# A change to a kernel

A Trainium2 kernel in raw Bass. Each change is traced through the code before it is run; then its result is given, and at the end why.

## The inputs

From the reference program:

~~~python
D_MODEL = 1024
BATCH = 1
SEQ = 512
DEPTH = 1
DEC_BATCH = 8
DEC_SEQ = 8
PAST_LEN = 1024
PAGE_SIZE = 128
POOL_WIDTH = D_MODEL // 2
POOL_WINDOWS = (2, 4, 8, 16)
POOL_GROUPS = len(POOL_WINDOWS)
POOL_GROUP_WIDTH = POOL_WIDTH // POOL_GROUPS
POOL_STATE = max(POOL_WINDOWS) - 1
HEAD_DIM = 64
N_HEADS = (D_MODEL - POOL_WIDTH) // HEAD_DIM
N_KV = 2
REP = N_HEADS // N_KV
NSA_WIDTH = N_HEADS * HEAD_DIM
KV_WIDTH = N_KV * HEAD_DIM
L_CMP = 32
STRIDE = 16
L_SEL = 64
TOP_N = 16
WINDOW = 512
N_BUCKETS = 32
MAX_DIST = 128
D_FF = ((8 * D_MODEL // 3 + 127) // 128) * 128
IN_WIDTH = POOL_WIDTH + NSA_WIDTH + 6 * KV_WIDTH + 3 * N_HEADS
ALPHA = (2.0 * DEPTH) ** 0.25
BETA = (8.0 * DEPTH) ** -0.25
Q_BLOCK = 64
LN_EPS = 1e-5
NEG = -1e30
kernel_name = "hymba_pool_nsa_macaron_decode_step"
~~~

The reference program's inputs, by name, type and shape:

~~~text
x_prompt: float32 [1, 512, 1024]
x_sample: float32 [8, 8, 1024]
c_prompt: float32 [1, 1024]
c_sample: float32 [8, 1024]
cache_k_cmp: float32 [1, 80, 128, 2, 64]
cache_v_cmp: float32 [1, 80, 128, 2, 64]
cache_k_slc: float32 [1, 80, 128, 2, 64]
cache_v_slc: float32 [1, 80, 128, 2, 64]
page_table: int32 [8, 8]
state_k_win: float32 [1, 8, 512, 2, 64]
state_v_win: float32 [1, 8, 512, 2, 64]
state_pool: float32 [1, 8, 15, 512]
w_ada: float32 [1, 1024, 9216]
b_ada: float32 [1, 9216]
ln_gain: float32 [1, 3, 1024]
ln_bias: float32 [1, 3, 1024]
w_ffn1_in: float32 [1, 1024, 5632]
w_ffn1_out: float32 [1, 2816, 1024]
w_ffn2_in: float32 [1, 1024, 5632]
w_ffn2_out: float32 [1, 2816, 1024]
w_in: float32 [1, 1024, 1816]
w_phi_k1: float32 [1, 2048, 64]
w_phi_k2: float32 [1, 64, 64]
w_phi_v1: float32 [1, 2048, 64]
w_phi_v2: float32 [1, 64, 64]
cmp_pos: float32 [1, 32, 64]
w_pool: float32 [1, 4, 128, 128]
pool_scale: float32 [1, 512]
w_out: float32 [1, 1024, 1024]
rel_bias: float32 [8, 32]
~~~

## The kernel

This version passes the check below. Parts that the changes do not touch are left out, as marked.

~~~python
from contextlib import ExitStack
import numpy as np
import concourse.bass as bass
from concourse import mybir
F32 = mybir.dt.float32
F32R = mybir.dt.float32r
I32 = mybir.dt.int32
ALU = mybir.AluOpType
ACT = mybir.ActivationFunctionType
AX = mybir.AxisListType
P = 128
D = 1024
KT = D // P
TP = 512
NB = 8
NI = 8
TS = NB * NI
T = TP + TS
HT = T // 2
NC = 1 + NB
TT, NT = 96, T // 96
FF = 2816
FT = FF // P
NH, NG, REP, DH = 8, 2, 4, 64
PAST, PAGE = 1024, 128
NPG = PAST // PAGE
WIN = 512
LC, STR = 32, 16
CP = (TP - LC) // STR + 1
# ... lines 30 to 43 left out
WCH = KT * P
OUTK = (8, 7, 7)
# ... lines 46 to 48 left out
CH0, SL0 = {}, {}
_c, _s = 0, [0, 0]
for _n, _k, _a, _b in PHASES:
    CH0[_n], SL0[_n] = _c, tuple(_s)
    _c, _s = _c + _k, [_s[0] + _a, _s[1] + _b]
NCHUNK = _c
PV_BADA, PV_G, PV_B, PV_PS = 0, 72, 96, 120
PV_N = 124
SHIFT = (0, 24, 48)
SCALE = (8, 32, 56)
GATE = (16, 40, 64)
ACOL = 256
ADA_PRE, ADA_IN, ADA_OUT = 8, FT, 36 - 8 - FT
# ... lines 62 to 67 left out
def build(nc, x_prompt, x_sample, c_prompt, c_sample, cache_k_cmp, cache_v_cmp, cache_k_slc, cache_v_slc,
# ... lines 69 to 73 left out
    ds = bass.ds
    with ExitStack() as ctx:
        def sb(name, shape, dt=F32, where=ctx):
            return where.enter_context(nc.sbuf_tensor(name, shape, dt))
        def sem(name):
            return ctx.enter_context(nc.semaphore(name))
        XT = sb("XT", [P, KT, T])
        RAW = sb("RAW", [P, 2, WCH])
        WH = sb("WH", [P, 2, WCH], F32R)
        WL = sb("WL", [P, 2, WCH], F32R)
        AW = sb("AW", [P, 2, WCH])
        ADA = sb("ADA", [P, 72, NC])
        PV = sb("PV", [P, PV_N])
        CT = sb("CT", [P, KT, 32])
        SEL = sb("SEL", [P, NC])
        IDN = sb("IDN", [P, P])
        ONE = sb("ONE", [P, P])
        EPSC = sb("EPSC", [P, 1])
        IX = sb("IX", [1, NB * NPG], I32)
        T2 = sb("T2", [P, 2, T])
        RSUM = sb("RSUM", [P, P])
        COV = sb("COV", [P, NBLK])
        JV = sb("JV", [P, NBLK - 3])
        RCN = sb("RCN", [P, PST])
# ... lines 98 to 103 stand in the diff
        HH = sb("HH", [P, FT, T], F32R, over)
        HL = sb("HL", [P, FT, T], F32R, over)
        over.close()
        AR2N, AR1N = 2 * KT * T, 2 * FT * T
        AR2 = sb("AR2", [P, AR2N])
        AR1 = sb("AR1", [P, AR1N])
        def carve(ar, size, sizes):
            at, out = 0, {}
            for name, n in sizes:
                out[name] = ar[:, at:at + n]
                at += n
# ... lines 115 to 123 stand in the diff
        BTD = nc.dram_tensor("bt_dram", [NH, BTW], F32, kind="Internal").ap()
        BWD = nc.dram_tensor("bw_dram", [NH, BWW], F32, kind="Internal").ap()
        raw_full = [sem("raw_full0"), sem("raw_full1")]
# ... lines 127 to 129 left out
        slot_free = [sem("slot_free0"), sem("slot_free1")]
        ada_full = [sem("ada_full0"), sem("ada_full1")]
        apre_full = [sem(f"apre_full{n}") for n in range(ADA_PRE)]
        ada_mm = sem("ada_mm")
        ada_s = sem("ada_s")
        ada_sum = sem("ada_sum")
        hh_done = sem("hh_done")
        hl_done = sem("hl_done")
        consts = sem("consts")
# ... lines 139 to 145 left out
        ct_ready = sem("ct_ready")
        pv_t = sem("pv_t")
        x_t = sem("x_t")
# ... lines 149 to 151 left out
        stat_in, stat_mm = sem("stat_in"), sem("stat_mm")
        PIVOT_SUM, PIVOT, Z_SUM, Z_LAST, MEAN, RSTD = (lambda i, q=q: 6 * i + q + 1 for q in range(6))
        PIVOT_MM, PIVOT_BC, PART_MM, ZLAST_MM, SQLAST_MM, MEAN_BC, RSTD_BC = (lambda i, q=q: 7 * i + q + 1 for q in range(7))
        dev_ready = sem("dev_ready")
# ... lines 156 to 163 stand in the diff
        us_ready = sem("us_ready")
        xn_read = sem("xn_read")
        uh_done = sem("uh_done")
        u_split = sem("u_split")
        y_t = [sem("y_t0"), sem("y_t1")]
        y_a, y_d = sem("y_a"), sem("y_d")
        y_out = sem("y_out")
        YN = AR1[:, 0:5 * D].rearrange("p (t n) -> p t n", t=5)
        def y_bank(t, half):
            return ((0, 1, 2, 3, 2), (6, 7, 0, 1, 3))[half][t]
        def y_evac(eng, t, half):
            n = P if t < 4 else TS
            eng.wait_ge(y_t[half], t + 1)
            dst, src = YN[0:n, t, half * 512:half * 512 + 512], ps[0:n, y_bank(t, half), :]
            if eng is nc.scalar:
                nc.scalar.activation(dst, src, ACT.Copy).then_inc(y_a, 1)
            else:
                nc.vector.tensor_copy(dst, src).then_inc(y_d, 1)
        def psv(s):
            return ps[:, 2 * s:2 * s + 2, 0:HT]
        def tok2(ap):
            return ap.rearrange("p (h t) -> p h t", h=2)
        def tile_at(tensor, m):
            return tensor[:, ds(m, 1), :].rearrange("p a (h t) -> p (a h) t", h=2)
        def load_chunk(sp, n, slot, parts):
            sp.wait_ge(split_done, n + 1)
            for dst, src in parts:
                sp.dma_start(dst, src).then_inc(raw_full[slot], 16)
# ... lines 192 to 194 left out
        for ph, k, _a2, _b2 in PHASES:
# ... lines 196 to 199 left out
        def landed(ph, slot, k):
            return RF0[ph][slot] + 16 * DMAS[ph] * (k + 1)
        def hi(act, n, slot, full):
            act.wait_ge(raw_full[slot], full)
            act.wait_ge(chunk_mm, n + 1)
            nc.scalar.activation(WH[:, slot, :], RAW[:, slot, :], ACT.Copy).then_inc(hi_done, 1)
        def lo(dve, n, slot):
# ... lines 207 to 220 stand in the diff
                                                  R[:, k, h * HT:(h + 1) * HT], start=(k == 0 and q == 0),
# ... lines 222 to 227 stand in the diff
                if hook is not None and k == 6:
                    hook()
                if made is not None:
                    pe.wait_ge(u_split, made + k + 1)
                for q, (W, R) in enumerate(((WH, RH), (WH, RL), (WL, RH))):
# ... lines 233 to 245 left out
        def split_args(ph, j, it=None, per=0):
            n = CH0[ph] + j
            slot = n % 2
            k = (j - (slot - CH0[ph]) % 2) // 2
            full = landed(ph, slot, k)
            if it is not None:
                n = n + it * per
                full = full + it * (16 * DMAS[ph] * (per // 2))
            return n, slot, full
        AFTER = ("ffn1_in", "w_in", "ffn2_in")
        UCNT = (0, 1, 3)
        def mod_dve(m, i):
            buf = T2[:, m % 2, :]
            if m >= 2:
                nc.vector.wait_ge(u_split, KT * UCNT[i] + m - 1)
# ... lines 261 to 264 left out
            sc = ADA[:, SCALE[i] + m, 1:NC].unsqueeze(2).to_broadcast([P, NB, NI])
# ... lines 266 to 268 left out
            nc.vector.tensor_tensor(us, us, sh, ALU.add).then_inc(u32_ready, 1)
        def mod_lo(dve, m, i):
            dve.wait_ge(uh_done, KT * UCNT[i] + m + 1)
            nc.vector.tensor_tensor(UL[:, m, :], T2[:, m % 2, :], UH[:, m, :].bitcast(F32),
                                    ALU.subtract).then_inc(u_split, 1)
        def mod_hi(act, m, i):
            act.wait_ge(u32_ready, KT * i + m + 1)
            nc.scalar.activation(UH[:, m, :], T2[:, m % 2, :], ACT.Copy).then_inc(uh_done, 1)
        SQA = AR2[:, 0:KT * T].rearrange("p (m t) -> p m t", m=KT)
        SQB = AR1[:, AR1N - KT * T:AR1N].rearrange("p (m t) -> p m t", m=KT)
# ... lines 279 to 285 stand in the diff
                                      start=True, stop=True)
# ... lines 287 to 294 stand in the diff
            token_sums(RS, 4, 0).then_inc(stat_mm, 1)
        def pivot_spread(pe, i):
            pe.wait_ge(stat_in, PIVOT(i))
            token_spread(PIV, 6).then_inc(stat_mm, 1)
        def part_sums(pe, i):
            pe.wait_ge(stat_in, Z_SUM(i))
            token_sums(RS, 4, 0)
        def ln_pe(pe, i):
            pe.wait_ge(sq_summed, i + 1)
            token_sums(SQS[i][:, 0, :], 4, NT).then_inc(stat_mm, 1)
            pe.wait_ge(stat_in, Z_LAST(i))
            token_sums(XT[:, KT - 1, :], 5, 0).then_inc(stat_mm, 1)
            pe.wait_ge(slot_free[0], SL0[f"ln{i}"][0] + 1)
            pe.wait_ge(sq_ready, KT * (i + 1))
            token_sums(SQS[i][:, KT - 1, :], 0, 0).then_inc(stat_mm, 1)
            pe.wait_ge(stat_in, MEAN(i))
            token_spread(MUS, 6).then_inc(stat_mm, 1)
            pe.wait_ge(stat_in, RSTD(i))
            token_spread(RSV, 4).then_inc(stat_mm, 1)
        def pivot_dve(dve, i, tiles):
            dve.wait_ge(stat_mm, PIVOT_MM(i))
            nc.vector.tensor_scalar(PIV, ps[0:TT, 4, 0:NT], 1.0 / (tiles * P), None, ALU.mult).then_inc(stat_in, 1)
        def deviations(dve, i, m0, m1):
            dve.wait_ge(stat_mm, PIVOT_BC(i))
            for m in range(m0, m1):
                nc.vector.tensor_tensor(tok2(SQS[i][:, m, :]), tok2(XT[:, m, :]), BMU, ALU.subtract).then_inc(dev_ready, 1)
        def squares(act, i, m0, m1):
            for m in range(m0, m1):
                act.wait_ge(dev_ready, KT * i + m + 1)
                nc.scalar.activation(SQS[i][:, m, :], SQS[i][:, m, :], ACT.Square).then_inc(sq_ready, 1)
# ... lines 325 to 338 left out
        def ln_dve(dve, i, mod):
            dve.wait_ge(stat_mm, PART_MM(i))
            nc.vector.tensor_scalar(STT[:, NT:3 * NT], ps[0:TT, 4, 0:2 * NT], 1.0 / D, None, ALU.mult)
            nc.vector.drain()
            dve.wait_ge(stat_mm, ZLAST_MM(i))
            nc.vector.scalar_tensor_tensor(out=MUS, in0=ps[0:TT, 5, 0:NT], scalar=1.0 / D, in1=ZA,
                                           op0=ALU.mult, op1=ALU.add).then_inc(stat_in, 1)
# ... lines 346 to 350 left out
            nc.vector.tensor_tensor(REST, QA, REST, ALU.subtract)
            nc.vector.drain()
            dve.wait_ge(stat_mm, SQLAST_MM(i))
            nc.vector.scalar_tensor_tensor(out=VAR, in0=ps[0:TT, 0, 0:NT], scalar=1.0 / D, in1=REST,
                                           op0=ALU.mult, op1=ALU.add).then_inc(var_ready, 1)
            nc.vector.drain()
# ... lines 357 to 391 stand in the diff
                    nc.scalar.activation(XT[:, m, :], XT[:, m, :], ACT.Identity,
                                         bias=PV[:, PV_B + 8 * i + m:PV_B + 8 * i + m + 1],
                                         scale=PV[:, PV_G + 8 * i + m:PV_G + 8 * i + m + 1]).then_inc(ln_out, 1)
# ... lines 395 to 398 left out
                if m >= 2:
                    act.wait_ge(u_split, KT * UCNT[mod] + m - 1)
                nc.scalar.activation(T2[:, m % 2, 0:TP], XT[:, m, 0:TP], ACT.Identity, bias=ADA[:, SHIFT[mod] + m, 0:1],
                                     scale=ADA[:, SCALE[mod] + m, 0:1]).then_inc(xn_read, 1)
                act.wait_ge(us_ready, KT * (mod - 1) + m + 1)
                act.wait_ge(xn_read, KT * (mod - 1) + m + 1)
                nc.scalar.activation(UH[:, m, :], T2[:, m % 2, :], ACT.Copy).then_inc(uh_done, 1)
        def ln_pool(pool, i, mod):
            sq = SQS[i]
            for m in range(1, KT - 1):
                pool.wait_ge(sq_ready, KT * i + m + 1)
# ... lines 410 to 417 stand in the diff
                    pool.wait_ge(u_split, KT * UCNT[mod] + m - 1)
                xs = XT[:, m, TP:T].rearrange("p (b t) -> p b t", b=NB)
                us = T2[:, m % 2, TP:T].rearrange("p (b t) -> p b t", b=NB)
                sc = ADA[:, SCALE[mod] + m, 1:NC].unsqueeze(2).to_broadcast([P, NB, NI])
                sh = ADA[:, SHIFT[mod] + m, 1:NC].unsqueeze(2).to_broadcast([P, NB, NI])
# ... lines 423 to 436 stand in the diff
                                            PV[:, PV_B + 8 * i + m:PV_B + 8 * i + m + 1], ALU.mult, ALU.add).then_inc(ln_out, 1)
        def residual(dve, m, s, gate, count):
            dve.wait_ge(chunk_mm, count)
            g = ADA[:, ds(m + GATE[gate], 1), :]
            buf = T2[:, 0, :]
            nc.vector.tensor_tensor(buf[:, 0:HT].unsqueeze(1), ps[:, 2 * s:2 * s + 1, 0:HT],
                                    g[:, :, 0:1].to_broadcast([P, 1, HT]), ALU.mult)
            nc.vector.tensor_tensor(buf[:, HT:TP].unsqueeze(1), ps[:, 2 * s + 1:2 * s + 2, 0:TP - HT],
                                    g[:, :, 0:1].to_broadcast([P, 1, TP - HT]), ALU.mult)
            nc.vector.tensor_tensor(buf[:, TP:T].rearrange("p (b t) -> p b t", b=NB),
                                    ps[:, 2 * s + 1, TP - HT:HT].rearrange("p (b t) -> p b t", b=NB),
                                    g[:, 0, 1:NC].unsqueeze(2).to_broadcast([P, NB, NI]),
                                    ALU.mult).then_inc(slot_free[s], 1)
# ... lines 450 to 453 left out
            nc.vector.tensor_tensor(RS[:, :].unsqueeze(1), RS[:, :].unsqueeze(1), XT[:, ds(m, 1), :], ALU.add)
        def ffn_pe(pe, i):
            a, b = f"ffn{i}_in", f"ffn{i}_out"
            def in_body(it, first):
                for j in range(4):
                    s = j % 2
# ... lines 460 to 471 stand in the diff
                in_body(it, False)
            if i == 1:
                ada_add(pe, ADA_PRE + ADA_IN - 1, 1, 4, 2 * ADA_IN * NC)
            pe.wait_ge(hl_done, FT * i + 1)
            def out_body(it, ada):
                for s in range(2):
                    pe.wait_ge(slot_free[s], SL0[b][s] + 1 + it)
                    k0 = 0
                    n = it * 2 + (s + ADA_PRE + ADA_IN)
                    for c, nk in enumerate(OUTK):
# ... lines 482 to 489 stand in the diff
            with pe.Fori(0, KT // 2 - 1) as it:
                out_body(it, i == 1)
            it = KT // 2 - 1
            for s in range(2):
                pe.wait_ge(slot_free[s], SL0[b][s] + 1 + it)
                k0 = 0
                for c, nk in enumerate(OUTK):
                    j = 3 * s + c
                    product(pe, CH0[b] + it * 6 + j, (CH0[b] + j) % 2, s, k0, nk, HH, HL, c == 0, c == 2)
                    k0 += nk
                    if j == 0:
                        pivot_sums(pe, 2 * i - 2)
                    elif j == 1:
                        pivot_spread(pe, 2 * i - 2)
                    elif j == 4:
# ... lines 505 to 512 stand in the diff
            for j in range(4):
                q = 4 * (FT // 2 - 1) + j
                ph, k = next_chunk(a, q)
                in_act(act, i, a, FT // 2 - 1, j, split_args(ph, k))
            assert ADA_OUT // 2 == KT // 2 - 1
            with act.Fori(0, KT // 2 - 1) as it:
# ... lines 519 to 530 left out
        def in_act(act, i, a, it, j, nxt):
            if nxt:
                hi(act, *nxt)
            if i == 1 and j == 2:
                ada_copy(act, it * 2 + ADA_PRE, 0, 1)
            f = it * 2 + j // 2
            if j % 2 == 0:
                act.wait_ge(chunk_mm, CH0[a] + it * 4 + (j + 3))
                nc.scalar.activation(tok2(MU[:, :]), psv(0), ACT.Silu).then_inc(slot_free[0], 1)
            else:
                act.wait_ge(slot_free[1], SL0[a][1] + 2 + it * 2 + j // 2)
                nc.scalar.activation(HH[:, ds(f, 1), :], T2[:, 0, :].unsqueeze(1), ACT.Copy).then_inc(hh_done, 1)
            if i == 1 and j == 3:
                ada_copy(act, it * 2 + (ADA_PRE + 1), 1, 1)
# ... lines 545 to 556 left out
        def ffn_dve(dve, i):
# ... lines 558 to 586 left out
            for j in range(6):
# ... lines 588 to 594 left out
                elif j == 2:
                    deviations(dve, q, 0, 4)
                    residual(dve, KT - 2, 0, 0 if i == 1 else 2, CH0[b] + it * 6 + (2 + 3))
                    nc.vector.drain()
                    dve.sem_inc(stat_in, 1)
                elif j == 3:
                    deviations(dve, q, 4, KT - 1)
# ... lines 602 to 619 stand in the diff
                    c = j % 3
                    k0, nk = sum(OUTK[:c]), OUTK[c]
# ... lines 622 to 629 stand in the diff
            with sp.Fori(ADA_OUT // 2 if i == 1 else 0, KT // 2) as it:
                out_body(it, False)
        wav = w_ada[0].rearrange("(k p) n -> p k n", p=P)
        def ada_load(sp, n, half):
            sp.wait_ge(ada_mm, n * 2 + (half + 1))
            sp.dma_start(AW[:, half, :].rearrange("p (k n) -> p k n", k=4),
                         wav[:, 4 * half:4 * half + 4, ds(n * ACOL, ACOL)]).then_inc(ada_full[half], 16)
        def ada_part(pe, n, odd, half, pre=None):
            if half == 0:
                pe.wait_ge(ada_s, n + 1)
            if pre is None:
                pe.wait_ge(ada_full[half], (n - ADA_PRE) * 16 + 16)
                src = AW[:, half, :]
            else:
                pe.wait_ge(apre_full[n], 16)
                src = pre[:, half * 4 * ACOL:(half + 1) * 4 * ACOL]
            for k in range(4):
                mm = nc.tensor.matmul(ps[32 * k:32 * k + 32, 6 + odd, 0:ACOL], CT[:, 4 * half + k, :],
# ... lines 648 to 663 stand in the diff
                                    PV[:, dst:dst + n].unsqueeze(2).to_broadcast([P, n, NC]), ALU.add)
            nc.vector.drain()
        def ada_fold(i):
            g = PV[:, PV_G + 8 * (i - 1):PV_G + 8 * i].unsqueeze(2).to_broadcast([P, KT, NC])
            b = PV[:, PV_B + 8 * (i - 1):PV_B + 8 * i].unsqueeze(2).to_broadcast([P, KT, NC])
            sc, sh = (ADA[:, q[i]:q[i] + KT, :] for q in (SCALE, SHIFT))
# ... lines 670 to 675 left out
        def ada_evac_in(dve):
            dve.wait_ge(ada_sum, 2 + ADA_PRE + 1 + ADA_IN)
# ... lines 678 to 694 left out
        QT = v1["QT"].rearrange("p (m t) -> p m t", m=15)
        NAT = v1["NAT"].rearrange("p (t n) -> p t n", t=5)
        NATP = v1["PX"][:, 0:1024].rearrange("p (t n) -> p t n", t=2)
        MKC, MVC, MKS, MVS, MKW, MVW, MG = 8, 9, 10, 11, 12, 13, 14
# ... lines 699 to 702 left out
        def win_parts(slot, c0, c1):
            wv = w_in[0].rearrange("(k p) n -> p k n", p=P)
            dst = RAW[:, slot, :].rearrange("p (k n) -> p k n", k=KT)
            return [(dst[:, :, 0:64], wv[:, :, c0]), (dst[:, :, 64:128], wv[:, :, c1])]
        NATG = []
# ... lines 708 to 710 left out
        for k, t in enumerate((3, 4)):
            NATG.append((t, (0, 1, 2, 3), NATP[:, k, :]))
        def attn_sp(sp):
            a = "w_in"
# ... lines 715 to 723 stand in the diff
                sp.dma_start(WPHI[:, kv], w1[0].rearrange("(l p) h -> p l h", p=P)).then_inc(phi_full, 16)
            sp.wait_ge(ix_in, 16)
            with sp.Fori(0, 2) as it:
# ... lines 727 to 739 left out
            slot = n0 % 2
            dst = RAW[:, slot, :].rearrange("p (k n) -> p k n", k=KT)
# ... lines 742 to 745 left out
            def out_load(q, j):
                slot = (n0 + j) % 2
                cols = ds((q + j) * P, P)
                dst = RAW[:, slot, :].rearrange("p (k n) -> p k n", k=KT)
# ... lines 750 to 895 left out
        def nat_pe(pe, k0, k1):
            for k in range(k0, k1):
                t, tiles, dst = NATG[k]
# ... lines 899 to 904 left out
        def nat_act(act, k0, k1):
            for k in range(k0, k1, 2):
                t, tiles, dst = NATG[k]
# ... lines 908 to 910 left out
        def nat_dve(dve, k0, k1):
            for k in range(k0 + 1, k1, 2):
                t, tiles, dst = NATG[k]
# ... lines 914 to 1124 left out
        def attn_act(act):
            a = "w_in"
            def evac(m, s, scale, n):
                act.wait_ge(chunk_mm, n + 3)
                dst = QT[:, ds(m, 1), :].rearrange("p a (h t) -> p (a h) t", h=2)
# ... lines 1130 to 1134 left out
            for m0, its, scale in ((4, 2, QSC), (8, 3, 1.0)):
                with act.Fori(0, its) as it:
                    for j in range(2):
                        n, slot, full = split_args(a, m0 + j + 1, it, 2)
# ... lines 1139 to 1177 left out
            with act.Fori(0, REP) as it:
                for i in range(16):
# ... lines 1180 to 1184 left out
                    if i % 2 == 1:
                        k = i - 1
                        nk = (item(k)[1] + 1) * P
# ... lines 1188 to 1198 left out
            def keys(it):
                act.wait_ge(ss_mm, it + 1)
                for k in range(6):
                    act.wait_ge(sk_t, it * 6 + (k + 7))
                    dst = KTS[:, k // 2, 512 * (k % 2):512 * (k % 2) + 512] if k < 4 else KTW[:, k - 4, 0:512]
                    nc.scalar.activation(dst, ps[:, 4 + k % 2, :], ACT.Copy).then_inc(sk_a, 1)
            def pair_act(it, load, last):
# ... lines 1206 to 1222 left out
                nc.scalar.activation(SPT[:, 1024:1536], ps[:, 4, :], ACT.Copy).then_inc(sp_a, 1)
# ... lines 1224 to 1238 left out
            act.wait_ge(o_d, 2)
            act.wait_ge(pm_done, 4)
            act.wait_ge(kv_out, 16 * KV_STORES)
# ... lines 1242 to 1250 stand in the diff
                n, slot, _f = split_args(*next_chunk(a, j))
                lo(dve, n, slot)
            dve.wait_ge(win_done, 15)
# ... lines 1254 to 1301 left out
            with dve.Fori(0, REP) as it:
# ... lines 1303 to 1311 left out
                def evac(i):
                    nk = (item(i)[1] + 1) * P
# ... lines 1314 to 1345 left out
            with dve.Fori(0, 4) as it:
# ... lines 1347 to 1401 left out
                nc.vector.tensor_tensor(OW[:, 0:DH], OW[:, 0:DH], SO[:, 2], ALU.add).then_inc(ow_ready, 1)
                nc.vector.drain()
            for m in range(KT):
                dve.wait_ge(uh_done, KT * 2 + m + 1)
                nc.vector.tensor_tensor(UL[:, m, :], QT[:, m, :], UH[:, m, :].bitcast(F32), ALU.subtract).then_inc(u_split, 1)
            nc.vector.memset(RS[:, :], 0.0)
            nc.vector.drain()
# ... lines 1409 to 1419 stand in the diff
                    residual_last(dve, 1, 1, CH0["w_out"] + j + 3)
                    continue
                residual(dve, j, j % 2, 1, CH0["w_out"] + j + 3)
# ... lines 1423 to 1426 left out
        LP = LC // 2
# ... lines 1428 to 1432 left out
        PM = AR1[:, oPM:oPM + 4 * LP * 32].rearrange("p (v g l n) -> p v g l n", v=2, g=NG, l=LP)
# ... lines 1434 to 1436 left out
        KSN = v3["KSN"].rearrange("p (b j n) -> p b j n", b=2, j=NPG)
        KWN = v3["KWN"].rearrange("p (b j n) -> p b j n", b=2, j=4)
        VWN = v3["VWN"].rearrange("p (b j n) -> p b j n", b=2, j=4)
        KTS = v3["KTS"].rearrange("p (b t) -> p b t", b=2)
        KTW = v3["KTW"].rearrange("p (b t) -> p b t", b=2)
# ... lines 1442 to 1470 left out
        BV = MU[:, 144:146]
# ... lines 1472 to 1571 left out
        def prompt_blocks(eng, kv):
            for g in range(NG):
                for q in range(2):
                    src = QT[64 * g:64 * g + 64, MKC + kv, :]
                    src = bass.AP(src.tensor, src.offset + q, [list(src.ap[0]), [2, LP], [STR, CP]])
                    dst = PM[64 * q:64 * q + 64, kv, g, :, 0:CP]
# ... lines 1578 to 1586 left out
        def compress_evac(eng, kv, q):
            for b in range(NB):
# ... lines 1589 to 1591 left out
                for g in range(NG):
                    dst = KT8[64 * q:64 * q + 64, g, b]
                    src = ps[64 * g:64 * g + 64, 2 * (b % 2) + q, :].rearrange("p (j l) -> p l j", l=8)
# ... lines 1595 to 1606 left out
        def compress_gelu(act, kv):
# ... lines 1608 to 1614 left out
            nc.scalar.activation(HG[:, NB * CS:NB * CS + CP], ps[:, 6 + kv, 0:CP], ACT.Gelu_apprx_tanh,
                                 bias=BV[:, kv:kv + 1]).then_inc(hg_ready, 1)
        block = ctx.enter_context(nc.Block())
        @block.sync
        def _(sp):
            sp.dma_start(CN[0:1, :], c_prompt).then_inc(c_in, 16)
            sp.dma_start(CN[1:NC, :], c_sample).then_inc(c_in, 16)
            for at, src in ((PV_BADA, b_ada[0].rearrange("(t p) -> t p", p=P)),
# ... lines 1623 to 1625 left out
                sp.dma_start(PVN[at:at + src.shape[0], :], src).then_inc(vec_in, 16)
            for t in range(4):
                sp.dma_start(XN[:, t, :], x_prompt[0, t * P:(t + 1) * P, :]).then_inc(x_in, 16)
# ... lines 1629 to 1637 stand in the diff
            for t, half, done, count in ((0, 0, y_a, 1), (1, 0, y_a, 2), (2, 0, y_d, 1), (3, 0, y_d, 2), (4, 0, y_d, 3),
                                         (0, 1, y_a, 3), (1, 1, y_d, 4), (2, 1, y_a, 4), (3, 1, y_d, 5), (4, 1, y_a, 5)):
                sp.wait_ge(done, count)
                dst = y_p[0, t * P:(t + 1) * P, :] if t < 4 else y_s.rearrange("b t n -> (b t) n")
                sp.dma_start(dst[:, half * 512:half * 512 + 512],
                             YN[0:P if t < 4 else TS, t, half * 512:half * 512 + 512]).then_inc(y_out, 16)
# ... lines 1644 to 1646 left out
        def _(pool):
# ... lines 1648 to 1653 left out
            nc.gpsimd.affine_select(out=IDN[:, :], in_=IDN[:, :], compare_op=ALU.not_equal, fill=1.0, base=0,
                                    pattern=[[-1, P]], channel_multiplier=1).then_inc(consts, 1)
# ... lines 1656 to 1700 left out
        def _(act):
            act.sem_inc(kt_a, 2)
            act.sem_inc(ada_s, 2)
# ... lines 1704 to 1706 left out
            nc.scalar.activation(CSL[0:NC, :], CN[0:NC, :], ACT.Silu).then_inc(c_silu, 1)
            act.wait_ge(c_t, 1)
# ... lines 1709 to 1725 stand in the diff
            ln_act(act, 0, 1)
            attn_act(act)
# ... lines 1728 to 1733 left out
        def _(pe):
            pe.sem_inc(chunk_mm, 2)
            pe.sem_inc(ada_mm, 2)
            pe.sem_inc(ada_sum, 2)
# ... lines 1738 to 1743 left out
            pe.wait_ge(consts, 1)
            pe.wait_ge(c_silu, 1)
            for k in range(KT):
                mm = nc.tensor.transpose(ps[:, 6, k * NC:(k + 1) * NC], CSL[0:NC, k * P:(k + 1) * P], IDN[0:NC, 0:NC])
# ... lines 1748 to 1769 stand in the diff
            ln_pe(pe, 1)
            ffn_pe(pe, 2)
            ln_pe(pe, 2)
            for s in range(2):
                pe.wait_ge(slot_free[s], SL0["y"][s] + 1)
            def y_tile(t, m):
                n = P if t < 4 else TS
                return nc.tensor.transpose(ps[0:n, y_bank(t, m // 4), (m % 4) * P:(m % 4 + 1) * P],
                                           XT[:, m, t * P:t * P + n], IDN[:, :])
            for m in range(KT):
                pe.wait_ge(ln_out, 2 * KT + m + 1)
                for t in range(4):
                    if m == 4 and t >= 2:
                        pe.wait_ge(y_a, t - 1)
                    mm = y_tile(t, m)
                    if m % 4 == 3:
                        mm.then_inc(y_t[m // 4], 1)
            pe.wait_ge(y_d, 1)
            for k in range(4):
                mm = y_tile(4, k)
# ... lines 1790 to 1795 left out
        def _(dve):
# ... lines 1797 to 1804 left out
            dve.sem_inc(slot_free[0], 1)
            dve.sem_inc(slot_free[1], 1)
# ... lines 1807 to 1825 stand in the diff
            ln_dve(dve, 1, 2)
            ffn_dve(dve, 2)
            ln_dve(dve, 2, None)
            for t, half in ((2, 0), (3, 0), (4, 0), (1, 1), (3, 1)):
                y_evac(dve, t, half)
# ... lines 1831 to 1854 left out
~~~

## The check

Each version is built for the chip and then run in the instruction-level simulator with its race detector on. The run must end, and the outputs must be finite and agree with the reference within bounds. A version can fail by a data race, a semaphore race, a deadlock, NaN or inf, wrong values, a read of memory that it has not written, or a refusal by the build. The simulator fills memory that was never written with NaN and refuses most reads of bytes that still belong to an earlier tile. The race detector takes semaphore waits and drains, with what follows from them, as order. Queue order serves between TensorE's matmuls and transposes, except in the row-tile case below; on another engine it does not order a compute instruction's write after an earlier compute instruction's read, whatever the distance. It also counts as data races, when nothing orders them, two engines on one PSUM bank and 32-partition quadrant, reads included; two matmuls from different row tiles of one tiling mode into one bank and quadrant; and two Pool instructions in which different Q7 cores both read or both write the same 16 partitions, the cores being counted from each operand's start partition. A wait on an engine's compute instruction covers its earlier compute instructions. Most reads of SBUF or PSUM bytes last written under another tensor's name are refused, padding included.

## Change 1, to the kernel above

~~~diff
--- before.py
+++ after.py
@@ -98,6 +98,7 @@
         MU = sb("MU", [P, T])
         RS = sb("RS", [P, T])
         STT = sb("STT", [TT, 9 * NT])
+        ADS = RS[:, 0:2 * ACOL]
         over = ExitStack()
         UH = sb("UH", [P, KT, T], F32R, over)
         UL = sb("UL", [P, KT, T], F32R, over)
@@ -115,9 +116,10 @@
             assert at <= size, (at, size)
             return out
         v0 = carve(AR1, AR1N, [("XN", 5 * D), ("CN", D), ("CSL", D), ("PVN", P), ("TAB", NBKT), ("BT", BTW), ("BW", BWW),
-                               ("AP", ADA_PRE * 1024)])
-        AP1, AP2 = (v.rearrange("p (s n) -> p s n", n=KT * ACOL) for v in (v0["AP"], AR2[:, 0:ADA_PRE * 1024]))
-        APRE = [(AP1, AP2)[n % 2][:, n // 2, :] for n in range(ADA_PRE)]
+                               ("AP", (ADA_PRE - 1) * KT * ACOL)])
+        AP = v0["AP"].rearrange("p (s n) -> p s n", n=KT * ACOL)
+        APRE = [AP[:, n, :] for n in range(ADA_PRE - 1)] + [AW[:, :, :].rearrange("p s n -> p (s n)")]
+        PRE = [c for q in range(ADA_PRE // 2) for c in (q, q + ADA_PRE // 2)]
         XN = v0["XN"].rearrange("p (t n) -> p t n", t=5)
         CN, CSL, PVN, TAB, BT, BW = (v0[k] for k in ("CN", "CSL", "PVN", "TAB", "BT", "BW"))
         ps = ctx.enter_context(nc.psum_tensor("ps", [P, 8, 512], F32))
@@ -156,8 +158,6 @@
         sq_ready = sem("sq_ready")
         sq_summed = sem("sq_summed")
         var_ready, sd_ready = sem("var_ready"), sem("sd_ready")
-        mu_copied = sem("mu_copied")
-        centered = sem("centered")
         normed = sem("normed")
         ln_out = sem("ln_out")
         u32_ready = sem("u32_ready")
@@ -207,14 +207,16 @@
             dve.wait_ge(hi_done, n + 1)
             nc.vector.tensor_tensor(WL[:, slot, :], RAW[:, slot, :], WH[:, slot, :].bitcast(F32),
                                     ALU.subtract).then_inc(split_done, 1)
-        def first_pair(pe, ph, made):
+        def first_begin(pe, ph):
             pe.wait_ge(split_done, CH0[ph] + 1 + 3)
             for s in range(2):
                 pe.wait_ge(slot_free[s], SL0[ph][s] + 1)
-            for k in range(KT):
-                pe.wait_ge(u_split, made + k + 1)
-                for s in range(2):
-                    w = (CH0[ph] + s) % 2
+        def first_step(pe, ph, made, k0, nk):
+            for s in range(2):
+                w = (CH0[ph] + s) % 2
+                for k in range(k0, k0 + nk):
+                    if s == 0:
+                        pe.wait_ge(u_split, made + k + 1)
                     for q, (W, R) in enumerate(((WH, UH), (WH, UL), (WL, UH))):
                         for h in range(2):
                             mm = nc.tensor.matmul(ps[:, 2 * s + h, 0:HT], W[:, w, k * P:(k + 1) * P],
@@ -222,6 +224,11 @@
                                                   stop=(k == KT - 1 and q == 2))
                     if k == KT - 1:
                         mm.then_inc(chunk_mm, 1)
+        def first_pair(pe, ph, made):
+            first_begin(pe, ph)
+            for k in range(KT - 2):
+                first_step(pe, ph, made, k, 1)
+            first_step(pe, ph, made, KT - 2, 2)
         def product(pe, n, wslot, uslot, k0, nk, RH, RL, first, last, made=None, hook=None):
             pe.wait_ge(split_done, n + 3)
             for k in range(nk):
@@ -279,7 +286,6 @@
         SQS = (SQA, SQB, SQA)
         PIV, ZA, QA, MUS, DEV, REST, VAR, SDV, RSV = (STT[:, q * NT:(q + 1) * NT] for q in range(9))
         BMU, BRS = ps[:, 6:8, 0:HT], ps[:, 4:6, 0:HT]
-        OWN = 4
         def token_sums(src, bank, col):
             for j in range(NT):
                 mm = nc.tensor.matmul(ps[0:TT, bank, col + j:col + j + 1], src[:, j * TT:(j + 1) * TT], ONE[:, 0:1],
@@ -287,8 +293,8 @@
             return mm
         def token_spread(stat, bank):
             for j in range(NT):
-                mm = nc.tensor.matmul(ps[:, bank + j // 3, (j % 3) * TT:(j % 3 + 1) * TT],
-                                      stat[:, j:j + 1].to_broadcast([TT, P]), IDN[0:TT, 0:TT], start=True, stop=True)
+                mm = nc.tensor.transpose(ps[:, bank + j // 3, (j % 3) * TT:(j % 3 + 1) * TT],
+                                         stat[:, j:j + 1].to_broadcast([TT, P]), IDN[0:TT, 0:TT])
             return mm
         def pivot_sums(pe, i):
             pe.wait_ge(stat_in, PIVOT_SUM(i))
@@ -357,35 +363,30 @@
             dve.sem_inc(slot_free[0], 1)
             dve.wait_ge(sd_ready, i + 1)
             nc.vector.reciprocal(RSV, SDV).then_inc(stat_in, 1)
+            def center(m):
+                nc.vector.tensor_tensor(tok2(XT[:, m, :]), tok2(XT[:, m, :]), BMU, ALU.subtract)
+            dve.wait_ge(stat_mm, MEAN_BC(i))
+            center(0)
+            center(1)
             if mod is not None:
                 lo(dve, *split_args(AFTER[mod], 1)[:2])
-            def center(m):
-                if m < OWN:
-                    nc.vector.tensor_tensor(XT[:, m, :], XT[:, m, :], MU[:, :], ALU.subtract)
-            dve.wait_ge(mu_copied, i + 1)
-            center(0)
-            center(1)
             dve.wait_ge(stat_mm, RSTD_BC(i))
             nc.vector.drain()
             for m in range(KT + 1):
                 if m < KT:
-                    if 2 <= m < OWN:
+                    if m >= 2:
                         nc.vector.drain()
-                    if m >= OWN:
-                        dve.wait_ge(centered, (KT - OWN) * i + m - OWN + 1)
                     nc.vector.tensor_tensor(tok2(XT[:, m, :]), tok2(XT[:, m, :]), BRS, ALU.mult).then_inc(normed, 1)
-                    if m + 2 < OWN:
+                    if m + 2 < KT:
                         center(m + 2)
                 if mod is not None and m >= 1:
                     mod_lo(dve, m - 1, mod)
         def ln_act(act, i, mod):
             squares(act, i, KT - 1, KT)
+            act.wait_ge(var_ready, i + 1)
+            nc.scalar.activation(SDV, VAR, ACT.Sqrt, bias=EPSC[0:TT, :]).then_inc(sd_ready, 1)
             if mod is not None:
                 hi(act, *split_args(AFTER[mod], 1))
-            act.wait_ge(var_ready, i + 1)
-            nc.scalar.activation(SDV, VAR, ACT.Sqrt, bias=EPSC[0:TT, :]).then_inc(sd_ready, 1)
-            act.wait_ge(stat_mm, MEAN_BC(i))
-            nc.scalar.activation(tok2(MU[:, :]), BMU, ACT.Copy).then_inc(mu_copied, 1)
             for m in range(KT):
                 act.wait_ge(normed, KT * i + m + 1)
                 if mod is None:
@@ -410,8 +411,6 @@
                 pool.drain()
                 a = nc.gpsimd.tensor_tensor(sq[:, 0, :], sq[:, 0, :], sq[:, m, :], ALU.add)
             a.then_inc(sq_summed, 1)
-            def center(m):
-                nc.gpsimd.tensor_tensor(XT[:, m, :], XT[:, m, :], MU[:, :], ALU.subtract).then_inc(centered, 1)
             def modulated(m):
                 pool.wait_ge(normed, KT * i + m + 1)
                 if m >= 2:
@@ -423,14 +422,9 @@
                 nc.gpsimd.tensor_tensor(us, xs, sc, ALU.mult)
                 pool.drain()
                 nc.gpsimd.tensor_tensor(us, us, sh, ALU.add).then_inc(us_ready, 1)
-            pool.wait_ge(mu_copied, i + 1)
-            center(OWN)
-            for m in range(KT):
-                if mod is not None:
+            if mod is not None:
+                for m in range(KT):
                     modulated(m)
-                if 1 <= m < KT - OWN:
-                    center(OWN + m)
-            if mod is not None:
                 for m in range(KT):
                     pool.wait_ge(xn_read, KT * (mod - 1) + m + 1)
                     nc.gpsimd.tensor_scalar(XT[:, m, :], XT[:, m, :], PV[:, PV_G + 8 * i + m:PV_G + 8 * i + m + 1],
@@ -460,12 +454,13 @@
                     if not first or j > 1:
                         pe.wait_ge(slot_free[s], SL0[a][s] + 1 + it * 2 + j // 2)
                         product(pe, CH0[a] + it * 4 + j, (CH0[a] + j) % 2, s, 0, KT, UH, UL, True, True)
-                    elif j == 0:
-                        first_pair(pe, a, KT * (0 if i == 1 else 3))
+                    elif j == 0 and i == 2:
+                        first_pair(pe, a, KT * 3)
                     if i == 1:
                         n = it * 2 + (j // 2 + ADA_PRE)
-                        ada_part(pe, n, j // 2, j % 2)
                         if j % 2 == 1:
+                            ada_part(pe, n, j // 2, 0)
+                            ada_part(pe, n, j // 2, 1)
                             ada_add(pe, n - 1, 1 - j // 2, 4, it * (4 * NC) + (j // 2) * 2 * NC)
             in_body(0, True)
             with pe.Fori(1, FT // 2) as it:
@@ -482,8 +477,9 @@
                         j = 3 * s + c
                         product(pe, CH0[b] + it * 6 + j, (CH0[b] + j) % 2, s, k0, nk, HH, HL, c == 0, c == 2)
                         k0 += nk
-                        if ada and c < 2:
-                            ada_part(pe, n, s, c)
+                        if ada and c == 1:
+                            ada_part(pe, n, s, 0)
+                            ada_part(pe, n, s, 1)
                     if ada:
                         ada_add(pe, n, s, 5, it * (4 * NC) + s * 2 * NC)
             assert ADA_OUT // 2 == KT // 2 - 1
@@ -505,8 +501,9 @@
                         part_sums(pe, 2 * i - 2)
         def ffn_act(act, i):
             a, b = f"ffn{i}_in", f"ffn{i}_out"
+            hi(act, *split_args(a, 2))
             for j in range(4):
-                in_act(act, i, a, 0, j, split_args(a, j + 1) if j else None)
+                in_act(act, i, a, 0, j, split_args(a, j + 1) if j > 1 else None)
             with act.Fori(1, FT // 2 - 1) as it:
                 for j in range(4):
                     in_act(act, i, a, it, j, split_args(a, j + 1, it, 4))
@@ -602,18 +599,29 @@
                     nc.vector.tensor_scalar(XT[:, KT - 1, :], XT[:, KT - 1, :], ALPHA, None, ALU.mult)
                     nc.vector.drain()
             residual_last(dve, q, 0 if i == 1 else 2, CH0[b] + it * 6 + (5 + 3))
+        def ffn_in_load(sp, i, it, j, w1):
+            a = f"ffn{i}_in"
+            slot = (CH0[a] + j) % 2
+            col = (it * 2 + j // 2) * P + (j % 2) * FF
+            load_chunk(sp, CH0[a] + it * 4 + j, slot,
+                       [(RAW[:, slot, :].rearrange("p (k n) -> p k n", k=KT),
+                         w1[0].rearrange("(k p) n -> p k n", p=P)[:, :, ds(col, P)])])
         def ffn_sp(sp, i, w1, w2):
             a, b = f"ffn{i}_in", f"ffn{i}_out"
-            w1v = w1[0].rearrange("(k p) n -> p k n", p=P)
             w2v = w2[0].rearrange("(k p) n -> p k n", p=P)
-            with sp.Fori(0, FT // 2) as it:
+            if i == 1:
                 for j in range(4):
-                    slot = (CH0[a] + j) % 2
-                    col = (it * 2 + j // 2) * P + (j % 2) * FF
-                    load_chunk(sp, CH0[a] + it * 4 + j, slot,
-                               [(RAW[:, slot, :].rearrange("p (k n) -> p k n", k=KT), w1v[:, :, ds(col, P)])])
-                    if i == 1:
-                        ada_load(sp, it * 2 + (j // 2 + ADA_PRE), j % 2)
+                    if j >= 2:
+                        ffn_in_load(sp, 1, 0, j, w1)
+                    if j % 2 == 1:
+                        ada_load(sp, j // 2 + ADA_PRE, 0)
+                        ada_load(sp, j // 2 + ADA_PRE, 1)
+            with sp.Fori(1 if i == 1 else 0, FT // 2) as it:
+                for j in range(4):
+                    ffn_in_load(sp, i, it, j, w1)
+                    if i == 1 and j % 2 == 1:
+                        ada_load(sp, it * 2 + (j // 2 + ADA_PRE), 0)
+                        ada_load(sp, it * 2 + (j // 2 + ADA_PRE), 1)
             def out_body(it, ada):
                 for j in range(6):
                     slot = (CH0[b] + j) % 2
@@ -622,8 +630,9 @@
                     load_chunk(sp, CH0[b] + it * 6 + j, slot,
                                [(RAW[:, slot, 0:nk * P].rearrange("p (k n) -> p k n", k=nk),
                                  w2v[:, k0:k0 + nk, ds((it * 2 + j // 3) * P, P)])])
-                    if ada and j % 3 < 2:
-                        ada_load(sp, it * 2 + (j // 3 + ADA_PRE + ADA_IN), j % 3)
+                    if ada and j % 3 == 1:
+                        ada_load(sp, it * 2 + (j // 3 + ADA_PRE + ADA_IN), 0)
+                        ada_load(sp, it * 2 + (j // 3 + ADA_PRE + ADA_IN), 1)
             if i == 1:
                 with sp.Fori(0, ADA_OUT // 2) as it:
                     out_body(it, True)
@@ -648,16 +657,16 @@
                                       src[:, k * ACOL:(k + 1) * ACOL], start=(half == 0), stop=(half == 1),
                                       tile_position=(0, 32 * k))
             mm.then_inc(ada_mm, 1)
-        def ada_add(pe, n, odd, bank, col):
+        def ada_add(pe, n, odd, bank, col, src=T2[:, 1, 0:2 * ACOL]):
             pe.wait_ge(ada_s, n + 3)
             for c in range(2):
-                mm = nc.tensor.matmul(ps[:, bank, ds(col + c * NC, NC)], T2[:, 1, odd * ACOL + c * P:odd * ACOL + (c + 1) * P],
+                mm = nc.tensor.matmul(ps[:, bank, ds(col + c * NC, NC)], src[:, odd * ACOL + c * P:odd * ACOL + (c + 1) * P],
                                       SEL[:, :], start=True, stop=True)
             mm.then_inc(ada_sum, 1)
-        def ada_copy(act, n, odd, late):
+        def ada_copy(act, n, odd, late, dst=T2[:, 1, 0:2 * ACOL]):
             act.wait_ge(ada_mm, n * 2 + 4)
             act.wait_ge(ada_sum, n + 1 + late)
-            nc.scalar.activation(T2[:, 1, odd * ACOL:(odd + 1) * ACOL], ps[:, 6 + odd, 0:ACOL], ACT.Copy).then_inc(ada_s, 1)
+            nc.scalar.activation(dst[:, odd * ACOL:(odd + 1) * ACOL], ps[:, 6 + odd, 0:ACOL], ACT.Copy).then_inc(ada_s, 1)
         def ada_evac(dst, bank, c0, n):
             nc.vector.tensor_tensor(ADA[:, dst:dst + n, :],
                                     ps[:, bank, c0:c0 + n * NC].rearrange("p (t c) -> p t c", c=NC),
@@ -715,9 +724,9 @@
             n0 = CH0[a]
             def columns(it, at, j, c0, c1, b):
                 load_chunk(sp, it * 2 + (n0 + at + j), (n0 + j) % 2, win_parts((n0 + j) % 2, ds(c0, 64), ds(c1, 64)))
-                if b is not None:
+                if b is not None and j == 1:
                     sp.wait_ge(chunk_mm, 2 + CH0["w_in"])
-                    for p in range(4 * j, 4 * j + 4):
+                    for p in range(NPG):
                         page_load(sp, 1, b, p, vpg_sp)
             sp.wait_ge(ada_mm, 2 + 72)
             for kv, w1 in enumerate((w_phi_k1, w_phi_v1)):
@@ -1242,9 +1251,11 @@
             for m in range(KT):
                 nc.scalar.activation(UH[:, m, :], QT[:, m, :], ACT.Copy).then_inc(uh_done, 1)
             for j in range(8):
+                if j == KT - 1:
+                    squares(act, 1, KT - 2, KT - 1)
                 hi(act, *split_args(*next_chunk("w_out", j)))
-                if j >= 5:
-                    squares(act, 1, 3 * j - 15, min(3 * j - 12, KT - 1))
+                if 5 <= j < KT - 1:
+                    squares(act, 1, 3 * j - 15, 3 * j - 12)
         def attn_dve(dve):
             a = "w_in"
             for j in range(1, 15):
@@ -1409,11 +1420,13 @@
             dve.wait_ge(ln_out, KT)
             for j in range(8):
                 n, slot, _f = split_args(*next_chunk("w_out", j))
+                if j == KT - 1:
+                    deviations(dve, 1, KT - 2, KT - 1)
                 lo(dve, n, slot)
                 if j == 4:
                     pivot_dve(dve, 1, 4)
-                elif j >= 5:
-                    deviations(dve, 1, 3 * j - 15, min(3 * j - 12, KT - 1))
+                elif 5 <= j < KT - 1:
+                    deviations(dve, 1, 3 * j - 15, 3 * j - 12)
                 if j == KT - 1:
                     nc.vector.tensor_scalar(XT[:, j, :], XT[:, j, :], ALPHA, None, ALU.mult)
                     nc.vector.drain()
@@ -1629,9 +1642,12 @@
             sp.dma_start(XN[0:TS, 4, :], x_sample.rearrange("b t n -> (b t) n")).then_inc(x_in, 16)
             sp.dma_start(TAB[0:NH, :], rel_bias).then_inc(tab_in, 16)
             sp.dma_start(IX[:, :], page_table.rearrange("(a b) n -> a (b n)", a=1)).then_inc(ix_in, 16)
-            for n in range(ADA_PRE):
+            for n, c in enumerate(PRE):
                 sp.dma_start(APRE[n].rearrange("p (k n) -> p k n", k=KT),
-                             wav[:, :, n * ACOL:(n + 1) * ACOL]).then_inc(apre_full[n], 16)
+                             wav[:, :, c * ACOL:(c + 1) * ACOL]).then_inc(apre_full[n], 16)
+                if n == 1:
+                    for j in range(2):
+                        ffn_in_load(sp, 1, 0, j, w_ffn1_in)
             ffn_sp(sp, 1, w_ffn1_in, w_ffn1_out)
             attn_sp(sp)
             ffn_sp(sp, 2, w_ffn2_in, w_ffn2_out)
@@ -1709,17 +1725,28 @@
             act.wait_ge(consts, 1)
             nc.scalar.activation(CT[:, :, 0:NC], ps[:, 6, 0:KT * NC].rearrange("p (k c) -> p k c", c=NC),
                                  ACT.Copy).then_inc(ct_ready, 1)
-            for f in range(KT):
-                s = f % 2
+            def x_evac(f):
                 act.wait_ge(x_t, f + 1)
-                nc.scalar.activation(XT[:, f, 0:TP], ps[:, 2 * s, :], ACT.Copy)
-                nc.scalar.activation(XT[:, f, TP:T], ps[:, 2 * s + 1, 0:TS], ACT.Copy).then_inc(slot_free[s], 1)
-            with act.Fori(0, ADA_PRE // 2) as it:
+                nc.scalar.activation(XT[:, f, 0:TP], ps[:, 0, :], ACT.Copy)
+                nc.scalar.activation(XT[:, f, TP:T], ps[:, 1, 0:TS], ACT.Copy).then_inc(slot_free[0], 1)
+            def ada_copies(q):
                 for n in range(2):
-                    ada_copy(act, it * 2 + n, n, 0)
+                    ada_copy(act, 2 * q + n, n, 0, ADS)
+            x_evac(0)
+            x_evac(2)
+            ada_copies(0)
+            x_evac(4)
+            x_evac(6)
             for j in range(2):
                 hi(act, *split_args("ffn1_in", j))
-            for m in range(KT):
+            mod_hi(act, 0, 0)
+            mod_hi(act, 1, 0)
+            ada_copies(1)
+            mod_hi(act, 2, 0)
+            mod_hi(act, 3, 0)
+            ada_copies(2)
+            ada_copies(3)
+            for m in range(4, KT):
                 mod_hi(act, m, 0)
             act.wait_ge(bt_out, 32)
             ffn_act(act, 1)
@@ -1748,22 +1775,36 @@
             mm.then_inc(c_t, 1)
             pe.wait_ge(vec_in, 64)
             nc.tensor.transpose(ps[:, 4, 0:PV_N], PVN[0:PV_N, :], IDN[0:PV_N, 0:PV_N]).then_inc(pv_t, 1)
+            def ada_parts(q):
+                for n in (2 * q, 2 * q + 1):
+                    for j in range(2):
+                        ada_part(pe, n, n % 2, j, APRE[n])
+            def ada_adds(q):
+                for n in (2 * q, 2 * q + 1):
+                    ada_add(pe, n, n % 2, 5 - q % 2, n * 2 * NC, ADS)
             pe.wait_ge(x_in, 80)
             for f in range(KT):
                 s = f % 2
+                if f == 4:
+                    pe.wait_ge(ct_ready, 1)
+                    pe.wait_ge(consts, 2)
+                    ada_parts(0)
+                elif f == 5:
+                    ada_adds(0)
                 pe.wait_ge(slot_free[s], f // 2 + 1)
                 for t in range(4):
                     nc.tensor.transpose(ps[:, 2 * s, t * P:(t + 1) * P], XN[:, t, f * P:(f + 1) * P], IDN[:, :])
                 nc.tensor.transpose(ps[:, 2 * s + 1, 0:TS], XN[0:TS, 4, f * P:(f + 1) * P],
                                     IDN[0:TS, 0:TS]).then_inc(x_t, 1)
-            pe.wait_ge(ct_ready, 1)
-            pe.wait_ge(consts, 2)
-            for n in range(ADA_PRE):
-                for j in range(2):
-                    ada_part(pe, n, n % 2, j, APRE[n])
-                if n:
-                    ada_add(pe, n - 1, (n - 1) % 2, 5, (n - 1) * 2 * NC)
-            ada_add(pe, ADA_PRE - 1, 1, 5, (ADA_PRE - 1) * 2 * NC)
+            first_begin(pe, "ffn1_in")
+            first_step(pe, "ffn1_in", 0, 0, 2)
+            for q in range(1, ADA_PRE // 2):
+                ada_parts(q)
+                if q == 3:
+                    pe.wait_ge(u_split, 3)
+                ada_adds(q)
+            for q in range(1, ADA_PRE // 2):
+                first_step(pe, "ffn1_in", 0, 2 * q, 2)
             ffn_pe(pe, 1)
             ln_pe(pe, 0)
             attn_pe(pe)
@@ -1807,19 +1848,30 @@
             dve.wait_ge(pv_t, 1)
             nc.vector.tensor_copy(PV[:, :], ps[:, 4, 0:PV_N])
             nc.vector.drain()
-            dve.wait_ge(ada_sum, 2 + ADA_PRE)
-            ada_evac(0, 5, 0, 2 * ADA_PRE)
-            nc.vector.tensor_scalar(ADA[:, 8:16, :], ADA[:, 8:16, :], 1.0, None, ALU.add)
-            nc.vector.drain()
-            dve.wait_ge(slot_free[0], 5)
-            dve.wait_ge(slot_free[1], 5)
-            for j in range(2):
-                lo(dve, *split_args("ffn1_in", j)[:2])
-            for m in range(KT + 1):
-                if m < KT:
+            def x_evac(f):
+                dve.wait_ge(x_t, f + 1)
+                nc.vector.tensor_copy(XT[:, f, 0:TP], ps[:, 2, :])
+                nc.vector.tensor_copy(XT[:, f, TP:T], ps[:, 3, 0:TS]).then_inc(slot_free[1], 1)
+            x_evac(1)
+            x_evac(3)
+            for q in range(ADA_PRE // 2):
+                dve.wait_ge(ada_sum, 2 + 2 * q + 2)
+                c = 4 * q * NC
+                ada_evac(SHIFT[0] + 2 * q, 5 - q % 2, c, 2)
+                ada_evac(SCALE[0] + 2 * q, 5 - q % 2, c + 2 * NC, 2)
+                sc = ADA[:, SCALE[0] + 2 * q:SCALE[0] + 2 * q + 2, :]
+                nc.vector.tensor_scalar(sc, sc, 1.0, None, ALU.add)
+                nc.vector.drain()
+                dve.wait_ge(slot_free[0], 2 if q == 0 else 5)
+                for m in (2 * q, 2 * q + 1):
                     mod_dve(m, 0)
-                if m >= 1:
-                    mod_lo(dve, m - 1, 0)
+                if q == 0:
+                    x_evac(5)
+                    x_evac(7)
+                    for j in range(2):
+                        lo(dve, *split_args("ffn1_in", j)[:2])
+                for m in (2 * q, 2 * q + 1):
+                    mod_lo(dve, m, 0)
             ffn_dve(dve, 1)
             ln_dve(dve, 0, 1)
             attn_dve(dve)
~~~

### Trace

1. Hunks in order.
 - ADS is new, a view of RS[:, 0:512].
 - The AP carve grows to 7*8*256 = 14336 columns of AR1; APRE[7] becomes AW; PRE gives the load order.
 - `mu_copied` and `centered` go.
 - `first_pair` splits into `first_begin` and `first_step` (banks 0-3).
 - `OWN` goes.
 - `token_spread` uses a transpose.
 - `ln_dve` centers all eight tiles from BMU (`ps[:, 6:8, 0:HT]`); the ACT copy to MU and the Pool centering go.
 - ada parts and loads are paired at odd j (AW, banks 6/7), in the FFN in and out bodies.
 - ACT issues hi(2) first.
 - SP issues chunks 0 and 1 early, and page loads move to j == 1.
 - The w_out deviation and square of tile 6 move ahead of the split at j == 7, which is that of ffn2_in's chunk 0.
 - The prologue interleaves x evacuation, ada chunks, modulation and the first matmuls.

2. Are the APRE bytes safe? The carve holds 5120+1024+1024+128+14336 = 21632 of 25344, leaving 3712 for TAB, BT and BW, whose widths are in lines left out. AW is 2*1024 = 2048 = KT*ACOL columns. `ada_load(8, 0)` waits for ada_mm >= 17. With 2 initial, that is 15 parts, the last being part (7, 0), the reader of AW half 0. Half 1 waits for 18. Both close exactly.

3. Does the permuted order land correctly? PRE = 0,4,1,5,2,6,3,7. For q = 1, n = 2 holds chunk 1 (tiles 2,3, shift) at column 4*NC, and n = 3 holds chunk 5 (tiles 10,11, scale) at 6*NC. The evacuation reads c = 4*NC and c + 2*NC from bank 4. They match; q = 3 likewise gives chunks 3 and 7.

4. Can the prologue deadlock?
 - At f = 4 PE runs parts 0 and 1 (ada_s waits 1 and 2, initial 2), then waits for slot_free[0] >= 3, met by x_evac(0) and x_evac(2).
 - ACT copies 0 and 1 at ada_mm 4 and 6.
 - `ada_adds(0)` at f = 5 brings ada_sum to 4, DVE's wait for q = 0.
 - DVE's slot_free[0] >= 2 is x_evac(0).
 - f = 7 needs slot_free[1] >= 4, which x_evac(5) gives after mod_dve(0) and mod_dve(1), neither of which depends on f = 7.
 - hi(0), hi(1), lo(0) and lo(1) then raise split_done to 4, which `first_begin` wants.
 - For q = 1 ACT copies after mod_hi(1), which needs only u32_ready 2. The middle trip q = 2 follows mod_hi(3), fed by q = 1. For q = 3, u_split >= 3 comes from q = 1's mod_lo.
 The circle does not close.

5. Do banks 4 and 5 collide in the prologue? `ada_adds(1)` writes bank 4 after ada_s from ACT, which has waited for u32_ready, so after DVE's PV copy out of bank 4. `ada_adds(2)` writes bank 5 after mod_hi(3), so after q = 0's evacuation. `ada_adds(3)` writes bank 4 behind the same kind of chain: u_split >= 3 follows q = 1's evacuation. ADS: copy n waits for ada_sum >= n+1, meaning add n-2 has finished reading that half. No conflict.

6. In the FFN at it = 0, j = 1, PE issues part 8 and then add 7 into bank 4 column 0, a dummy add. It waits for ada_s >= 10 = 2+8. DVE's bank 4 evacuation for q = 3 precedes mod_lo(7), and PE has already waited for u_split 8. Copy 9 wants ada_sum >= 11 = 2+8+1, so the dummy is counted. On SP, ada_load(9, 0) waits for 19, part (8, 0), which needs no chunk behind it. A middle trip, it = 5: `ada_load(18, 0)` wants 37, part (17, 0), issued at the previous j = 3. Last trip, it = 10: the same relation. Early hi(2) wants chunk_mm >= 3, chunk 0 done, and chunk 2's load needs lo(0) and, behind `ada_load(8, 0)` and `ada_load(8, 1)` on SP, parts (7, 0) and (7, 1).

7. Is `token_spread` legal? Input [96, 128] by broadcast, identity [96, 96], output [128, 96] fp32: shapes fit and each value passes through. Three blocks of 96 make 288 columns in a bank.

8. Moving tile 6's deviation ahead of the `lo` at j == 7: `residual` adds XT[:, m] into RS afterwards, so XT is consumed there already; the exact drain is in lines left out. The square waits for dev_ready. Page-load guards are also partly left out, and the verdict does not use them.

9. The removed copy: formerly ACT read BMU once, and DVE and Pool centered from MU. Now `center(m)` reads banks 6 and 7 on DVE, for all m. When is bank 6 or 7 next written? For i = 0 and i = 1, the next phase's `first_step` waits on u_split of every tile; mod_lo(5) onward is issued after center(7), which stands at m = 5. For i = 1, ffn2's PE work is in banks 0-3 first and has no ada parts. For i = 0, the start of attn_pe is left out.

10. For i = 2, mod is None. DVE runs mult(4) with `.then_inc(normed, 1)`, then center(6), drain, mult(5), then center(7). ACT does `act.wait_ge(normed, KT * i + m + 1)`; at m = 4 that is normed >= 21, met by mult(4). It writes XT[:, 4] and increments ln_out to 21. PE in the y phase: `pe.wait_ge(ln_out, 2 * KT + m + 1)` is 21 at m = 4, then y_tile(0, 4) writes y_bank(0, 1) = 6 and y_tile(1, 4) writes bank 7. The `m == 4 and t >= 2` wait does not apply to t = 0 or 1.

11. Does another wait close it? The slot_free waits before y concern the pairs in banks 0-3 and the increments given before centering, such as `dve.sem_inc(slot_free[0], 1)`; any such signal precedes center(6). y_d comes only from y_evac, after `ln_dve`, and PE waits for it after the m loop. The wait on mult(4) covers earlier DVE work, never center(6) or center(7), which come after it. Nothing orders those reads of `ps[:, 6:8, 0:HT]` against PE's writes. The Trainium skill's PSUM page makes a TensorE write beside a VectorE access on one bank and quadrant a PSUM_COLLISION; here even the bytes overlap, columns 0-127 of banks 6 and 7. Before the change, MEAN_BC was read by ACT's copy ahead of its own ln_out instructions, so those increments covered it.

12. Ranking: steps 2 to 7 show no earlier stop. The missing order in steps 10 and 11 is there on every schedule, since it rests on semaphores and not on timing. Wrong values could follow if PE overwrote the mean before center(7), but the detector would meet the race first. The forecast is a data race in the last LayerNorm, between DVE's centering reads of banks 6/7 and PE's output transposes.

Verdict before the run: it fails with a data race (chance of passing: 4 in 100).

### Result

The version failed with a data race.

~~~text
PsumBankConflict: PSUM bank conflict (core 0): PE WRITE(ps) and the earlier DVE READ(ps) both use PSUM bank 6, partitions 0-31, and nothing orders them: the earlier instruction is DVE instruction #922 and engine PE is only synchronized with DVE instructions through #919.
Prior Instruction I-9792 : DVE TensorTensor out=[dt.float32@XT_set+4032:[[4608, 128], [1, 576]]] in=[dt.float32@XT_set+4032:[[4608, 128], [1, 576]], dt.float32@ps_set+3072:[[4096, 128], [512, 2], [1, 288]]] op=AluOpType.subtract 
Current Instruction I-8374 :  PE Matmult wait:S[ln_out]>=21 out=[dt.float32@ps_set+3072:[[4096, 128], [1, 128]]] in=[dt.float32@IDN_set:[[128, 128], [1, 128]], dt.float32@XT_set+2304:[[4608, 128], [1, 128]]] start_tensor_calc=True stop_tensor_calc=True is_transpose=True tile_size=(128, 128) tile_position=(0, 0) 
~~~

## Trying a fix

Steps 10 and 11 found it: `XT_set+4032` is tile 7, so DVE #922 is `center(7)` reading bank 6. PE's transpose, released by `ln_out` >= 21, covers DVE only through #919, likely `mult(4)`. PE must first wait for a DVE instruction behind `center(7)`.

~~~diff
--- before.py
+++ after.py
@@ -1820,4 +1820,6 @@
             for m in range(KT):
                 pe.wait_ge(ln_out, 2 * KT + m + 1)
+                if m == 4:
+                    pe.wait_ge(normed, 2 * KT + 7)
                 for t in range(4):
                     if m == 4 and t >= 2:
~~~

In the last LayerNorm `normed` reaches 23 with the multiplication of tile 6, which DVE issues after `center(7)`, so both late reads of banks 6 and 7 are covered. DVE needs nothing from PE there, so no circle forms. Later PE writes follow the same wait. The failing instruction lies in the output phase, so the earlier phases probably ran; a value error or a later race hidden by this one remains the risk. Chance of passing: 91 in 100.

The patched version passed the check.

The run confirms that one wait closes the race and that nothing else in the check stood behind it; the patched version was not run on a chip. The patch cures the fault. It stands before all four transposes of tile 4, so those of t = 2 and 3, which write banks 0 and 1, wait for `normed` 23 too. In PE's queue they stand behind the transposes of t = 0 and 1, which must wait because they write banks 6 and 7, so the place of the wait adds no order beyond what the fix needs with the transposes in this sequence.

## Why change 1 failed

The deciding rule is in the check's text and the Trainium skill's PSUM page: two engines on one bank and quadrant need an order. In the starting kernel ACT's copy to `MU` was the centering's only read of the banks, and it preceded ACT's `ln_out` increments. By that page a chip reports PSUM_COLLISION when the two accesses overlap; the means could also be overwritten.

The trace in hindsight. The forecast was right, and steps 10 and 11 decided it. One detail of step 1 is false: in the FFN out body the ada parts and loads are paired at `c == 1` and `j % 3 == 1`, so at j = 1 and j = 4, not at odd j. The forecast does not rest on it. Recounted and holding: 21632 of 25344 columns, `ada_mm` 17 and 18 for chunk 8, 37 for chunk 18, `ada_sum` 11 for copy 9, and 288 columns per bank. Step 2's TAB, BT and BW widths, step 8's drain and page guards, and step 9's `attn_pe` rested on left-out lines. The patched version keeps all of these and passed, so under the check those doubts are settled.

To carry over. When a PSUM broadcast that was copied out once is instead read by each step of a loop, find the last such read and check that the wait before the bank's next writer covers it, including in the final phase, where PE does not wait on `u_split` as it does between the earlier phases.
